# A change to a kernel

A Trainium2 kernel in Tile. Each change is traced through the code before it is run; then its result is given, and at the end why.

## The inputs

From the reference program:

~~~python
D_MODEL = 1024
BATCH = 1
SEQ = 256
DEPTH = 1
HEAD_DIM = 64
RMS_EPS = 1e-6
NEG_INF = -1e30
ATTN_SCALE = HEAD_DIM ** -0.5
POOL_WIDTH = 512
POOL_GROUPS = 4
POOL_GROUP_DIM = POOL_WIDTH // POOL_GROUPS
POOL_WINDOWS = (2, 4, 8, 16)
SWA_Q_HEADS = 8
SWA_KV_HEADS = 2
SWA_GROUP = SWA_Q_HEADS // SWA_KV_HEADS
SWA_WINDOW = 128
SWA_BLOCK = 128
SWA_WIDTH = SWA_Q_HEADS * HEAD_DIM
SWA_KV_WIDTH = SWA_KV_HEADS * HEAD_DIM
MOBA_HEADS = 8
MOBA_BLOCK = 256
MOBA_TOPK = 3
MOBA_Q_CHUNK = 64
MOBA_WIDTH = MOBA_HEADS * HEAD_DIM
N_BRANCH = 3
IN_SIZES = (POOL_WIDTH, POOL_WIDTH,
            SWA_WIDTH, SWA_KV_WIDTH, SWA_KV_WIDTH, SWA_WIDTH,
            MOBA_WIDTH, MOBA_WIDTH, MOBA_WIDTH, MOBA_WIDTH,
            N_BRANCH * D_MODEL)
IN_WIDTH = sum(IN_SIZES)
DEPTH_2 = 2
CHUNK = 64
LEFT_CHUNKS = 8
BAND_CHUNKS = LEFT_CHUNKS + 1
BAND = BAND_CHUNKS * CHUNK
MIX_WIDTH = D_MODEL
RWKV_WIDTH = MIX_WIDTH // 2
ATT_WIDTH = MIX_WIDTH - RWKV_WIDTH
DECAY_LORA = 64
def setup_inputs(seed=0):
    out = dict(first_inputs(seed))
    for name, value in second_inputs(seed + 1).items():
        if name != "x":
            out[name + "_2"] = value
    return out
def setup_inputs(seed=0):
    import zlib
    import numpy as np
    out = dict(_drawn_inputs(seed))
    spreads = {}
    factors = {'sink_logits': 8.0,
     'l0_a0_2': 3.565,
     'l0_k_k_2': 4.249,
     'l0_lnx_b_2': 6.618,
     'l1_pw1_b_2': 6.966,
     'l1_dw_b_2': 3.564,
     'l1_ln_b_2': 7.48,
     'l1_pw2_b_2': 4.721}
    for name, (base, spread) in spreads.items():
        noise = np.random.default_rng([zlib.crc32(name.encode()), seed]).standard_normal(out[name].shape)
        drawn = base * np.exp(spread * noise) if base else spread * noise
        out[name] = __import__('jax').numpy.asarray(drawn.astype(out[name].dtype))
    for name, factor in factors.items():
        out[name] = (out[name] * factor).astype(out[name].dtype)
    return out
~~~

## The kernel

This version passes the check below. Parts that the changes do not touch are left out, as marked.

~~~python
import math
from contextlib import ExitStack
import numpy as np
import concourse.bass as bass
import concourse.tile as tile
from concourse import mybir
from concourse._compat import with_exitstack
F32 = mybir.dt.float32
F32R = mybir.dt.float32r
BF16 = mybir.dt.bfloat16
AF = mybir.ActivationFunctionType
ALU = mybir.AluOpType
AX = mybir.AxisListType
P = 128
S = 256
KT = 8
NEG = -1e30
EXP_HALF = math.exp(-0.5)
IN1_BLOCKS = (
    list(range(18, 22)) + list(range(22, 26)) + list(range(26, 30)) + list(range(8, 12)) + [12, 13]
    + list(range(0, 8)) + list(range(14, 18)) + list(range(30, 34)) + list(range(34, 58))
)
IN2_BLOCKS = [4, 5, 6, 7, 12, 0, 1, 2, 3, 8, 9, 10, 11, 14, 15, 16, 17, 13] + list(range(18, 26))
NQ = 6
NWARM = 12
SWA_PERM = [0, 4, 1, 5, 2, 6, 3, 7]
PK = {}
_PK_FIELDS = [
    ("norm_g", 8), ("final_norm_g", 8), ("pool_scale", 4), ("sink", 8), ("l0_norm_mix", 8), ("mu", 14),
    ("w0", 4), ("a0", 4), ("k_k", 4), ("k_a", 4), ("r_k", 4), ("lnx_w", 4), ("lnx_b", 4),
    ("l0_norm_ffn", 8), ("l1_norm_mix", 8), ("pw1_b", 16), ("dw_b", 8), ("ln_w", 8), ("ln_b", 8),
    ("pw2_b", 8), ("l1_norm_ffn", 8), ("final_norm", 8), ("dw", 248), ("taps", 8 * 4 * NQ),
]
_o = 0
for _n, _w in _PK_FIELDS:
    PK[_n] = (_o, _w)
    _o += _w
NPK = _o
CS = {}
_CS_FIELDS = [
    ("ident", 128), ("bones", 128), ("reset", 256), ("mq", 128), ("mk", 128),
    ("mdT", 64), ("eye64", 64), ("eye16", 256), ("sel", 4), ("hs", 32), ("hb", 128), ("eye32", 32),
]
_o = 0
for _n, _w in _CS_FIELDS:
    CS[_n] = (_o, _w)
    _o += _w
NCS = _o
def _consts():
    p = np.arange(P)[:, None]
    c = np.zeros((P, NCS), np.float32)
    def put(name, value):
        o, w = CS[name]
        c[:, o:o + w] = value
    r = p % 64
    j = np.arange(64)[None, :]
    put("ident", np.eye(P))
    put("bones", p // 64 == np.arange(P)[None, :] // 64)
    put("reset", np.broadcast_to(np.arange(S)[None, :] % 64 != 0, (P, S)))
    upper = r < j
    same = r // 16 == j // 16
    put("mq", np.concatenate([-1.0 * (upper & ~same), 1.0 * (r <= j)], 1))
    put("mk", np.concatenate([1.0 * upper, 1.0 * (r <= j)], 1))
    put("mdT", 1.0 * (upper & same))
    put("eye64", r == j)
    put("eye16", np.eye(16).reshape(1, 256))
    put("eye32", np.arange(32)[None, :] == p % 32)
    put("sel", np.concatenate([p % 2 == 0, p % 2 == 1, p // 32 % 2 == 0, p // 32 % 2 == 1], 1))
    put("hs", np.arange(32)[None, :] == p // 64)
    put("hb", np.arange(P)[None, :] // 64 == p % 32)
    k = np.arange(S)[None, :]
    moba = np.where(k <= 128 + p, 0.0, NEG)
    swa = np.where((k <= 128 + p) & (k > p), 0.0, NEG)
    swa[:, 128:] = moba[:, 128:]
    inv = [np.broadcast_to(1.0 / np.minimum(np.arange(S) + 1, w), (P, S)) for w in (2, 4, 8, 16)]
    early = np.concatenate([moba, swa] + inv, 1).astype(np.float32)
    return c, early
def _blocks(w, blocks):
    k, n = w.shape
    a = w.reshape(k // P, P, n // P, P).transpose(2, 1, 0, 3)
    return a[blocks].reshape(len(blocks), P, -1)
def _chan(v):
    return v.reshape(-1, P).T
def layout(d):
    x = d["x"][0]
    out = {"xT": x.T.reshape(KT, P, S).transpose(1, 0, 2)}
    w_in = d["w_in"][0].copy()
    for base in (1024, 1792):
        w_in[:, base:base + 512] = d["w_in"][0][:, base:base + 512].reshape(1024, 8, 64)[:, SWA_PERM].reshape(1024, 512)
    w_b = d["w_proj_b"][0].reshape(8, 64, 1024)[SWA_PERM].reshape(512, 1024)
    proj = np.concatenate([_blocks(w, list(range(8))).reshape(8, P, 4, P)
                           for w in (d["w_proj_a"][0], w_b, d["w_proj_c"][0])], 2)
    proj = proj.reshape(4, 2, P, 12, P).transpose(0, 2, 1, 3, 4).reshape(4, P, 3, 1024)
    proj = proj.transpose(0, 2, 1, 3).reshape(12, P, 1024)
    wo = _blocks(d["l0_w_out_2"], list(range(8))).reshape(4, 2, P, 2, 4, P)
    wo = wo.transpose(3, 0, 2, 1, 4, 5).reshape(8, P, 1024)
    def down(w):
        a = _blocks(w, list(range(8))).reshape(8, P, 4, 1024)
        return a.transpose(0, 2, 1, 3).reshape(32, P, 1024)
    pw2 = d["l1_pw2_2"]
    tail = _blocks(pw2[512:], list(range(8))).reshape(4, 2, P, 512).transpose(0, 2, 1, 3).reshape(4, P, 1024)
    pw2 = np.concatenate([pw2[:512].reshape(4, P, 1024), tail], 0)
    glu = [b for m in range(8) for b in (m, m + 8)]
    out["wall"] = np.concatenate([
        _blocks(w_in, IN1_BLOCKS), proj, _blocks(d["w_out"][0], list(range(8))),
        _blocks(d["l0_w_in_2"], IN2_BLOCKS), wo,
        _blocks(d["l0_ffn_up_2"], list(range(32))), down(d["l0_ffn_down_2"]),
        _blocks(d["l1_pw1_2"], glu), pw2,
        _blocks(d["l1_ffn_up_2"], list(range(32))), down(d["l1_ffn_down_2"]),
    ], 0)
    pk = np.zeros((P, NPK), np.float32)
    def put(name, value):
        o, w = PK[name]
        pk[:, o:o + w] = value
    put("norm_g", _chan(d["norm_g"][0]))
    put("final_norm_g", _chan(d["final_norm_g"]))
    put("pool_scale", _chan(d["pool_scale"][0]))
    put("sink", np.broadcast_to(d["sink_logits"][0][SWA_PERM], (P, 8)))
    put("l0_norm_mix", _chan(d["l0_norm_mix_2"]))
    put("mu", _chan(d["l0_shift_mu_2"]))
    for n in ("w0", "a0", "k_k", "k_a", "r_k", "lnx_w", "lnx_b", "norm_ffn"):
        name = "l0_norm_ffn" if n == "norm_ffn" else n
        put(name, _chan(d[f"l0_{n}_2"]))
    for n in ("norm_mix", "pw1_b", "dw_b", "ln_w", "ln_b", "pw2_b", "norm_ffn"):
        name = f"l1_{n}" if n.startswith("norm") else n
        put(name, _chan(d[f"l1_{n}_2"]))
    put("final_norm", _chan(d["final_norm_2"]))
    put("dw", d["l1_dw_2"].T.reshape(KT, P, 31).transpose(1, 0, 2).reshape(P, 248))
    t = d["l1_dw_2"][:4 * NQ].reshape(NQ, 4, KT, 4, 32)
    put("taps", t.transpose(1, 4, 2, 0, 3).reshape(P, -1))
    out["pk"] = pk
    out["cst"], out["early"] = _consts()
    out["lora"] = np.concatenate([np.concatenate([d["l0_w2_2"], d["l0_a2_2"]], 0), d["l0_g2_2"]], 1)
    out["poolw"] = d["pool_w"][0].transpose(1, 0, 2).reshape(P, 512)
    rb = d["l0_rel_bias_2"][:, ::-1]
    rb = np.concatenate([np.repeat(rb[:, :1], 127, 1), rb, np.repeat(rb[:, -1:], 128, 1)], 1)
    out["rel"] = np.stack([rb[:, 127 - p:127 - p + S] for p in range(P)])
    return {k: np.ascontiguousarray(v) for k, v in out.items()}
IN_NAMES = ["xT", "wall", "pk", "cst", "early", "poolw", "lora", "rel"]
NUNITS = 264
DEPTH = 3
RAW = 2
class Weights:
    def __init__(self, nc, wall, raw, hl):
        self.nc, self.wall, self.raw, self.hl = nc, wall, raw, hl
        self.rawt = {}
        self.ready = {}
        self.loaded = 0
        self.n = 0
    def load(self, g):
        nc = self.nc
        while self.loaded <= min(g, NUNITS // RAW - 1):
            i = self.loaded
            t = self.raw.tile([P, RAW, 1024], F32, tag="raw", name=f"raw{i}")
            src = self.wall[i * RAW:(i + 1) * RAW].rearrange("g p f -> p g f")
            if i == 0:
                nc.sync.dma_start(t[:, 0, 0:512], src[:, 0, 0:512])
                nc.sync.dma_start(t[:, 0, 512:1024], src[:, 0, 512:1024])
                nc.sync.dma_start(t[:, 1], src[:, 1])
            elif i < 3:
                nc.sync.dma_start(t[:, 0], src[:, 0])
                nc.sync.dma_start(t[:, 1], src[:, 1])
            else:
                nc.sync.dma_start(t, src)
            self.rawt[i] = t
            self.loaded += 1
    def upto(self, u):
        nc = self.nc
        while self.n <= min(u, NUNITS - 1):
            n = self.n
            g, j = divmod(n, RAW)
            self.load(g)
            src = self.rawt[g][:, j, :]
            hi = self.hl.tile([P, 1024], F32R, tag="wh", name=f"wh{n}")
            lo = self.hl.tile([P, 1024], F32R, tag="wl", name=f"wl{n}")
            for a, b in ([(0, 512), (512, 1024)] if n < 2 else [(0, 1024)]):
                nc.scalar.activation(hi[:, a:b], src[:, a:b], AF.Copy)
                nc.vector.tensor_tensor(lo[:, a:b], src[:, a:b], hi.bitcast(F32)[:, a:b], op=ALU.subtract)
            self.ready[n] = (hi, lo)
            self.n += 1
    def get(self, u, ahead=DEPTH):
        self.upto(u + ahead)
        return self.ready.pop(u)
def drain(*gens):
    live = list(gens)
    while live:
        for g in list(live):
            if next(g, "end") == "end":
                live.remove(g)
@with_exitstack
def network(ctx: ExitStack, tc, xT, wall, pk, cst, early, poolw, lora, rel, out):
    nc = tc.nc
    V, A, G, T = nc.vector, nc.scalar, nc.gpsimd, nc.tensor
    keep = ctx.enter_context(tc.tile_pool(name="keep", bufs=1))
    rawp = ctx.enter_context(tc.tile_pool(name="rawp", bufs=3))
    hlp = ctx.enter_context(tc.tile_pool(name="hlp", bufs=DEPTH + 1))
    act = ctx.enter_context(tc.tile_pool(name="act", bufs=1))
    psm = ctx.enter_context(tc.tile_pool(name="psm", bufs=1, space=bass.MemoryType.PSUM))
    uid = [0]
    def nm(s):
        uid[0] += 1
        return f"{s}{uid[0]}"
    def s4(name, dt=F32):
        return act.tile([P, 4, S], dt, tag="s4", bufs=26, name=nm(name))
    def s1w(name):
        return act.tile([P, 288], F32, tag="s1", bufs=18, name=nm(name))
    def s1(name):
        return s1w(name)[:, :S]
    PS = {"mm": 3, "at": 3, "aux": 2}
    def psum(tag, name):
        return psm.tile([P, 512], F32, tag=tag, bufs=PS[tag], name=nm(name))
    def mmps(name):
        return psum("mm", name)[:, :S]
    pkt = keep.tile([P, NPK], F32, name="pkt")
    cs = keep.tile([P, NCS], F32, name="cs")
    xr = keep.tile([P, KT, S], F32, name="xr")
    eps = keep.tile([P, 4], F32, name="eps")
    ones = keep.tile([P, P], F32, name="ones")
    warm2 = keep.tile([P, 1], F32, name="warm2")
    V.memset(eps[:, 0:1], 1e-6)
    V.memset(eps[:, 1:2], 1e-5)
    V.memset(eps[:, 2:3], 64e-5)
    V.memset(eps[:, 3:4], 1e-12)
    W = Weights(nc, wall, rawp, hlp)
    A.activation(warm2, eps[:, 0:1], AF.Sqrt)
    warm = act.tile([P, 512], BF16, tag="s1", bufs=18, name="warm")
    V.memset(warm, 0.0)
    V.memset(ones, 1.0)
    nc.scalar.dma_start(pkt[:, 0:KT], pk[:, 0:KT])
    nc.sync.dma_start(xr[:, 0:2], xT[:, 0:2])
    nc.scalar.dma_start(xr[:, 2:4], xT[:, 2:4])
    W.load(0)
    nc.scalar.dma_start(xr[:, 4:8], xT[:, 4:8])
    W.load(1)
    nc.sync.dma_start(pkt[:, KT:], pk[:, KT:])
    W.load(2)
    nc.sync.dma_start(cs, cst)
    wps = psum("aux", "warm")
    for i in range(NWARM):
        T.matmul(wps, warm[:, :P], warm, start=True, stop=True)
    def par(name, i):
        o, _ = PK[name]
        return pkt[:, o + i:o + i + 1]
    def parw(name):
        o, w = PK[name]
        return pkt[:, o:o + w]
    def con(name):
        o, w = CS[name]
        return cs[:, o:o + w]
    ident = con("ident")
    def mm(ps, l, r, start, stop, **kw):
        T.matmul(ps, l, r, start=start, stop=stop, **kw)
    def split(h, l, src, gain=None):
        if gain is None:
            A.activation(h, src, AF.Copy)
            V.tensor_tensor(l, src, h.bitcast(F32), op=ALU.subtract)
        else:
            A.activation(h, src, AF.Copy, scale=gain)
            V.scalar_tensor_tensor(l, src, gain, h.bitcast(F32), op0=ALU.mult, op1=ALU.subtract)
    class Pair:
        def __init__(self, name, n=KT):
            self.h = [s4(name + "h", F32R) for _ in range(n // 4)]
            self.l = [s4(name + "l", F32R) for _ in range(n // 4)]
        def at(self, k):
            return self.h[k // 4][:, k % 4, :], self.l[k // 4][:, k % 4, :]
        def put(self, k, src, gain=None):
            h, l = self.at(k)
            split(h, l, src, gain)
    def tiles(ps, w, off, pair, kts, first, last, **kw):
        hi, lo = w
        for i, kt in enumerate(kts):
            wh = hi[:, (off + i) * P:(off + i + 1) * P]
            wl = lo[:, (off + i) * P:(off + i + 1) * P]
            xh, xl = pair.at(kt)
            st = first and i == 0
            sp = last and i == len(kts) - 1
            mm(ps, wh, xh, st, False, **kw)
            mm(ps, wh, xl, False, False, **kw)
            mm(ps, wl, xh, False, sp, **kw)
    class Norm:
        def __init__(self, eng=None):
            self.acc = None
            self.eng = eng or V
        def add(self, src, gain=None):
            g = 1.0 if gain is None else gain
            if self.acc is None:
                self.acc = s1("acc")
                A.activation(self.acc, src, AF.Square, scale=g)
            else:
                sq = s1("sq")
                A.activation(sq, src, AF.Square, scale=g)
                self.eng.tensor_tensor(self.acc, self.acc, sq, op=ALU.add)
        def total(self):
            ps = psum("aux", "ss")[:, :S]
            mm(ps, ones, self.acc, True, True)
            return ps
    last_sd = [None]
    def rsq(src, scale, epsi, name):
        sd = s1("sd")
        last_sd[0] = A.activation(sd, src, AF.Sqrt, scale=scale, bias=eps[:, epsi:epsi + 1]).ins
        R = s1(name)
        V.reciprocal(R, sd)
        return R
    def rsq_wide(parts, scale, epsi):
        ss = psum("aux", "ss")[:, 0:2]
        for b in range(2):
            for i, src in enumerate(parts):
                mm(ss[:, b:b + 1], src[:, b * P:(b + 1) * P], ones[:, 0:1], b == 0 and i == 0, i == len(parts) - 1,
                   skip_group_check=True)
        st = act.tile([P, 8], F32, tag="st", bufs=6, name=nm("st"))
        last_sd[0] = A.activation(st[:, 0:2], ss, AF.Sqrt, scale=scale, bias=eps[:, epsi:epsi + 1]).ins
        V.reciprocal(st[:, 2:4], st[:, 0:2])
        R = psum("aux", "R")[:, :S]
        for b in range(2):
            mm(R[:, b * P:(b + 1) * P], st[:, 2 + b:3 + b].to_broadcast([P, P]), ident, b == 0, True, skip_group_check=True)
        return R
    unit = [0]
    def nextw(ahead=DEPTH):
        unit[0] += 1
        return W.get(unit[0] - 1, ahead)
    def lin_steps(pair, done):
        ps = mmps("lin")
        w = nextw()
        for k in range(8):
            tiles(ps, (w[0][:, k * P:], w[1][:, k * P:]), 0, pair, [k], k == 0, k == 7)
            if k == 7:
                done(ps)
            yield
    def lin8(pair, tag="mm", ahead=DEPTH):
        ps = psum(tag, "lin")[:, :S]
        tiles(ps, nextw(ahead), 0, pair, range(8), True, True)
        return ps
    def evac(dst, pair, R, tag="mm"):
        V.tensor_tensor(dst, lin8(pair, tag), R, op=ALU.mult)
    def tokens(dst, src, n):
        for b in range(2):
            ps = psum("aux", "tok")
            for i in range(n):
                T.transpose(ps[:, i * P:(i + 1) * P], src[:, i, b * P:(b + 1) * P], ident)
            A.activation(dst[:, b, :n * P], ps[:, :n * P], AF.Copy)
    last_exp = [None]
    class Head:
        def __init__(self, q, k, vt, vo, e, mask, po, sink=None, done=None):
            self.__dict__.update(q=q, k=k, vt=vt, vo=vo, e=e, mask=mask, po=po, sink=sink, done=done)
            self.rows = slice(64 * e, 64 * e + 64)
        def scores(self):
            q, k, mask, sink, rows = self.q, self.k, self.mask, self.sink, self.rows
            ps = psum("at", "sc")
            mm(ps[:, 0:256], q[rows, 128:256], k[rows, :], True, True)
            mm(ps[:, 256:384], q[rows, 0:128], k[rows, 0:128], True, True)
            sm = act.tile([P, 384], F32, tag="sm", bufs=4, name=nm("sm"))
            st = act.tile([P, 8], F32, tag="st", bufs=6, name=nm("st"))
            init = NEG if sink is None else sink
            V.tensor_tensor_reduce(sm[:, 0:256], ps[:, 0:256], mask, scale=0.125, scalar=init,
                                   op0=ALU.add, op1=ALU.max, accum_out=st[:, 0:1])
            V.tensor_tensor_reduce(sm[:, 256:384], ps[:, 256:384], mask[:, 128:256], scale=0.125, scalar=init,
                                   op0=ALU.add, op1=ALU.max, accum_out=st[:, 1:2])
            V.tensor_scalar(st[:, 2:4], st[:, 0:2], -1.0, None, op0=ALU.mult)
# ... lines 359 to 367 left out
        def flip(self):
            pt = psum("at", "pt")
            for i in range(3):
                T.transpose(pt[:, i * P:(i + 1) * P], self.sm[:, i * P:(i + 1) * P], ident)
            self.pT = act.tile([P, 384], F32, tag="pT", bufs=3, name=nm("pT"))
            A.activation(self.pT, pt[:, 0:384], AF.Copy)
        def values(self):
            vt, pT, rows = self.vt, self.pT, self.rows
            vo = slice(self.vo, self.vo + 64)
            po = self.po()
            mm(po[rows, 128:256], vt[:, 0, vo], pT[:, 0:128], True, False)
            mm(po[rows, 128:256], vt[:, 1, vo], pT[:, 128:256], False, True)
            mm(po[rows, 0:128], vt[:, 0, vo], pT[:, 256:384], True, True)
            if self.done:
                self.done(po)
    def heads(specs, lag=1):
        hs = []
        n = len(specs)
        for i in range(n + lag + 1):
# ... lines 387 to 392 left out
            if i < n:
                hs.append(specs[i]())
                hs[i].scores()
                yield
    def pairs(q, k, vt, dst, kslot, vslot, mask, sink=None, lag=1, tag="at"):
        specs = []
        for pr in range(4):
            box = []
            def po(box=box):
                if not box:
                    box.append(psum(tag, "po"))
                return box[0]
            for e in range(2):
                def done(p, pr=pr):
                    A.activation(dst[:, pr, :], p[:, :S], AF.Copy)
                def make(pr=pr, e=e, po=po, done=done if e else None):
                    return Head(q[:, pr, :], k[:, kslot(pr), :], vt, vslot(pr, e), e, mask(pr, e), po,
                                sink=sink(pr, e) if sink else None, done=done)
# ... lines 411 to 419 left out
    cq, ck, cv = s4("cq"), s4("ck"), s4("cv")
    with tc.manual_schedule(engines={mybir.EngineType.PE}):
        first = [lin8(x1, t, 0) for t in ("mm", "mm")]
        first.append(lin8(x1, "mm", 1))
        sq = [s4("sq"), s4("sq")]
        for i in range(2):
            A.activation(sq[i], xr[:, 4 * i:4 * i + 4], AF.Square)
        V.tensor_tensor(sq[0], sq[0], sq[1], op=ALU.add)
# ... lines 428 to 453 left out
    def step(gen):
        for _ in range(3):
            next(gen, None)
# ... lines 457 to 477 left out
        src = ax[g][:, :16 + S]
# ... lines 479 to 491 left out
    for _ in swa:
# ... lines 493 to 515 left out
    g12 = keep.tile([P, KT], F32, name="g12")
    omu = keep.tile([P, 14], F32, name="omu")
    oma = keep.tile([P, 4], F32, name="oma")
# ... lines 519 to 553 left out
    RR = rsq(nb.total(), 1.0 / 1024, 3, "RR")
    Ra = s1("Ra")
    A.activation(Ra, na.total(), AF.Sqrt, scale=1.0 / 1024, bias=eps[:, 0:1])
# ... lines 557 to 562 left out
    def shifted(dst, block, ps):
        u, d = s1("sh"), s1w("dif")
        G.memset(d[:, 0:1], 0.0)
        V.tensor_tensor(u, ps, RR, op=ALU.mult)
        A.activation(d[:, 1:S + 1], u, AF.Copy, scale=par("mu", block))
        def rest():
            V.scalar_tensor_tensor(dst, u, omu[:, block:block + 1], d[:, 0:S], op0=ALU.mult, op1=ALU.add)
        return rest
# ... lines 571 to 575 left out
        sq = s1("sq")
        A.activation(sq, rk_[:, pr, :], AF.Square, scale=par("k_k", pr))
        mm(pn[32 * pr:32 * pr + 32, :], con("hs"), sq, True, True, tile_position=(0, 32 * pr))
# ... lines 579 to 598 left out
        mm(ps, con("hb")[q, :], rn[q, :], True, True, tile_position=(32 * pr, 0))
# ... lines 600 to 602 left out
    V.tensor_tensor(sw, cum, sw, op=ALU.subtract)
    A.activation(ei, cum, AF.Exp, scale=EXP_HALF)
    A.activation(sw, sw, AF.Exp, scale=-EXP_HALF)
    A.activation(cum, cum, AF.Exp, scale=-EXP_HALF)
# ... lines 607 to 609 left out
    def ara(pr):
        return ar[pr // 2].rearrange("p (a b) s -> p a b s", a=2)[:, pr % 2]
    for pr in range(4):
        V.tensor_tensor(ara(pr)[:, 0, :], kk[:, pr, :], sw[:, pr, :], op=ALU.mult)
    V.tensor_tensor(kk, kk, ag, op=ALU.mult)
    V.tensor_tensor(kk, kk, ei, op=ALU.mult)
    for pr in range(4):
        V.tensor_tensor(ara(pr)[:, 1, :], rr_[:, pr, :], cum[:, pr, :], op=ALU.mult)
    ends = keep.tile([P, 4, 4], F32, name="ends")
    V.tensor_copy(ends, cum.rearrange("p a (n t) -> p n a t", n=4)[:, :, :, 63])
    be, ka = kk, ei
    def half(e):
        return slice(64 * e, 64 * e + 64)
    def each():
        for pr in range(4):
            for e in range(2):
                yield pr, e, half(e)
    halves = (half(0), half(1))
    def b4(m, w):
        return m[:, None, :].to_broadcast([P, 4, w])
    def v64(t):
        return t.rearrange("p (a b) -> p a b", a=4)
    eye = con("eye64")
    turn = [0]
    def sps(name):
        turn[0] += 1
        return psum(("aux", "at")[turn[0] % 2], name)
    def stage(l, r, name, tag=None):
        ps = (psum(tag, name) if tag else sps(name))[:, :S]
        for pr, e, rows in each():
            mm(ps[rows, pr * 64:pr * 64 + 64], l(rows, pr), r(rows, pr), True, True)
        return ps
    def flat(t):
        return lambda rows, pr: t[rows, pr * 64:pr * 64 + 64]
    def plain(ps, name, eng="a"):
        t = s1(name)
        if eng == "a":
            A.activation(t, ps, AF.Copy)
        else:
            V.tensor_copy(t, ps)
        return t
    def plus_eye(ps, name):
        t = s1(name)
        V.tensor_tensor(v64(t), v64(ps), b4(eye, 64), op=ALU.add)
        return t
# ... lines 655 to 657 left out
    def QB(n):
        return qbs[n // 2][:, n % 2]
    def QK(n):
        return qks[n // 2][:, n % 2]
    def turn64(dst, src, r):
        if r.start == 0:
            T.transpose(dst, src, ident[r, r])
        else:
            mm(dst, src, ident[r, r], True, True)
    def chunk_tokens(dst, src, name):
        for n2 in range(2):
            ps = psum("at", name)
            for c in range(2):
                for pr, e, r in each():
                    n = n2 * 2 + c
                    turn64(ps[r, c * S + pr * 64:c * S + pr * 64 + 64], src[r, pr, n * 64:(n + 1) * 64], r)
            A.activation(dst[:, 2 * n2:2 * n2 + 2, :], ps.rearrange("p (a b) -> p a b", a=2), AF.Copy)
# ... lines 675 to 680 left out
        V.tensor_copy(X, con("eye16"))
# ... lines 682 to 690 left out
        so, _ = CS["sel"]
# ... lines 692 to 707 left out
    def kappas():
        for n in range(4):
            tk = slice(n * 64, (n + 1) * 64)
            pk_ = psum("mm", "pk")
            for pr, e, r in each():
                mm(pk_[r, pr * P:(pr + 1) * P], ka[r, pr, tk], ara(pr)[r, :, tk], True, True)
                if pr == 1 and e == 1:
                    yield
            V.tensor_tensor(QK(n).rearrange("p a b c -> p a (b c)"), pk_.rearrange("p (a b) -> p a b", a=4),
                            b4(con("mk"), P), op=ALU.mult)
            yield
    def keys():
        for i in range(4):
            yield from lin_steps(x2, lambda ps: V.tensor_tensor(ak[:, i, :], ps, RR, op=ALU.mult))
    def fill():
        gens = [keys(), kappas()]
        for _ in range(8):
# ... lines 725 to 747 left out
    def more(n):
        for _ in range(n):
            next(filler, None)
    for pr in range(4):
        A.activation(ag[:, pr, :], ag[:, pr, :], AF.Identity, scale=par("k_a", pr), bias=oma[:, pr:pr + 1])
    V.tensor_tensor(rk_, rk_, ag, op=ALU.mult)
    with tc.manual_schedule(engines={mybir.EngineType.PE}):
# ... lines 755 to 771 left out
            V.tensor_tensor(v64(t), pbv[:, :, 0:64], b4(con("mdT"), 64), op=ALU.mult)
# ... lines 773 to 777 left out
        def on(k):
            for _ in range(k):
                next(steps, None)
        on(8)
        V.tensor_tensor(ei, rk_, ei, op=ALU.mult)
# ... lines 783 to 797 left out
    gs = act.tile([P, 48], F32, tag="gs", bufs=1, name=nm("gs"))
# ... lines 799 to 801 left out
    def output(n):
        tk = slice(n * 64, (n + 1) * 64)
        py = psum("aux", "py")[:, :S]
        for pr in range(4):
            c = slice(pr * 64, pr * 64 + 64)
            for r in halves:
                mm(py[r, c], QK(n)[r, pr, 1, :], vt[r, n, c], True, False)
            if n:
                for r in halves:
                    mm(py[r, c], ara(pr)[r, 1, tk], Ss[n][r, c], False, False)
            for r in halves:
                mm(py[r, c], QB(n)[r, pr, 1, :], us[n][r, c], False, True)
            if pr % 2 == 1:
                more(1)
        g0, g1 = gs[:, n * 4:n * 4 + 4], gs[:, 16 + n * 4:20 + n * 4]
        V.reduce_sum(g0, v64(py), axis=AX.X)
        V.tensor_scalar(g0, g0, 1.0 / 64, None, op0=ALU.mult)
        yd, ysq = s1("yd"), s1("ysq")
        V.tensor_tensor(v64(yd), v64(py), g0[:, :, None].to_broadcast([P, 4, 64]), op=ALU.subtract)
        A.activation(ysq, yd, AF.Square)
        V.reduce_sum(g1, v64(ysq), axis=AX.X)
        last_sqrt[0] = A.activation(g1, g1, AF.Sqrt, scale=1.0 / 64, bias=eps[:, 2:3]).ins
        g2 = gs[:, 32 + n * 4:36 + n * 4]
        V.reciprocal(g2, g1)
        V.tensor_tensor(v64(yd), v64(yd), g2[:, :, None].to_broadcast([P, 4, 64]), op=ALU.mult)
        yds.append(yd)
    def finish(n):
        tk = slice(n * 64, (n + 1) * 64)
        pyT = psum("aux", "pyT")[:, :S]
        for pr, e, r in each():
            turn64(pyT[r, pr * 64:pr * 64 + 64], yds[n][r, pr * 64:pr * 64 + 64], r)
        yo = s1("yo")
        V.tensor_tensor(v64(yo), v64(pyT), parw("lnx_w")[:, :, None].to_broadcast([P, 4, 64]), op=ALU.mult)
        V.tensor_tensor(v64(yo), v64(yo), bon[:, :, tk], op=ALU.add)
        V.tensor_tensor(v64(yo), v64(yo), gg[:, :, tk], op=ALU.mult)
        A.activation(yw.h[0][:, :, tk], v64(yo), AF.Copy)
        V.tensor_tensor(yw.l[0][:, :, tk], v64(yo), yw.h[0].bitcast(F32)[:, :, tk], op=ALU.subtract)
    with tc.manual_schedule(engines={mybir.EngineType.PE}):
        ee, eet, eeti, e2i, wf = ({} for _ in range(5))
        NT = s4("nT")
# ... lines 842 to 855 left out
        for n in range(4):
            A.activation(NT[:, n, :], stage(flat(wf[n]), flat(x0t[:, n, :]), "nt"), AF.Copy, scale=-1.0)
            more(2)
        Ss, us = [None], []
        for n in range(4):
            tk = slice(n * 64, (n + 1) * 64)
            ST = Ss[n]
            pz = psum("at", "pz")[:, :S]
            for pr in range(4):
                c = slice(pr * 64, pr * 64 + 64)
                for r in halves:
                    mm(pz[r, c], QK(n)[r, pr, 0, :], vt[r, n, c], True, ST is None)
                if ST is not None:
                    for r in halves:
                        mm(pz[r, c], ara(pr)[r, 0, tk], ST[r, c], False, True)
            zz = plain(pz, "zz", "v")
            more(2)
            uu = plain(stage(flat(NT[:, n, :]), flat(zz), "uu", "at"), "uu", "v")
            us.append(uu)
            more(2)
            if n < 3:
                pS = psum("at", "pS")[:, :S]
                for pr in range(4):
                    c = slice(pr * 64, pr * 64 + 64)
                    for r in halves:
                        mm(pS[r, c], kat[r, n, c], vt[r, n, c], True, False)
                    for r in halves:
                        mm(pS[r, c], bet[r, n, c], uu[r, c], False, True)
                sn = s1("sn")
                prev = pS
                if ST is not None:
                    V.tensor_tensor(sn, pS, ST, op=ALU.add)
                    prev = sn
                V.tensor_tensor(v64(sn), v64(prev), ends[:, n, :, None].to_broadcast([P, 4, 64]), op=ALU.mult)
                Ss.append(sn)
                output(n)
                if n:
# ... lines 893 to 897 left out
    finish(3)
    V.reciprocal(Ra, Ra)
    for i in range(2):
        G.tensor_scalar(relw[i], relw[i], 8.0, None, op0=ALU.mult)
        G.memset(relw[i][0:64, :, 192:256], NEG)
    avt = s4("avt").rearrange("p (b c) s -> p b (c s)", b=2)
    oa = s4("oa")
    for m in range(KT):
        V.scalar_tensor_tensor(xr[:, m, :], xr[:, m, :], par("final_norm_g", m), Ra, op0=ALU.mult, op1=ALU.mult)
    def wo_steps():
        for m in range(KT):
            ps = mmps("wo")
            if m % 2 == 0:
                w = nextw()
            for k in range(4):
                i = (m % 2) * 4 + k
                tiles(ps, (w[0][:, i * P:], w[1][:, i * P:]), 0, yw, [k], k == 0, k == 3)
                if k == 3:
                    V.tensor_tensor(xr[:, m, :], ps, xr[:, m, :], op=ALU.add)
                yield
    wos = wo_steps()
    with tc.issue_after(last_sqrt[0]), tc.manual_schedule(engines={mybir.EngineType.PE}):
        tokens(avt, av, 4)
        for i, _ in enumerate(pairs(aq, ak, avt, oa, lambda pr: pr, lambda pr, e: pr * 128 + e * 64,
                                    lambda pr, e: relw[(2 * pr + e) // 4][:, (2 * pr + e) % 4, :], lag=2, tag="aux")):
            for _ in range((0, 6, 1)[i] if i < 3 else (2, 1, 1)[i % 3]):
                next(wos, None)
        for _ in wos:
# ... lines 926 to 929 left out
    x3 = Pair("x3")
    for m in range(KT):
        ps = mmps("wo")
        if m % 2 == 0:
            w3 = nextw()
        tiles(ps, w3, (m % 2) * 4, yw, range(4, 8), True, True)
        V.tensor_tensor(xr[:, m, :], ps, xr[:, m, :], op=ALU.add)
        x3.put(m, xr[:, m, :], par("l0_norm_ffn", m))
        n3.add(xr[:, m, :])
    def ffn(pair, norm, after):
        sd = Pair("sd", 32)
        R2 = None
        for f in range(32):
            ps = lin8(pair)
            r = s1("r")
            A.activation(r, ps, AF.Relu)
            sq = s1("s")
            V.tensor_tensor(sq, r, r, op=ALU.mult)
            h, l = sd.at(f)
            A.activation(h, r, AF.Square)
            V.tensor_tensor(l, sq, h.bitcast(F32), op=ALU.subtract)
            if f == 1:
                R = rsq(norm.total(), 1.0 / 1024, 0, "Rf")
                R2 = s1("R2")
                V.tensor_tensor(R2, R, R, op=ALU.mult)
        for m in range(KT):
            ps = mmps("dn")
            for q in range(4):
                tiles(ps, nextw(), 0, sd, range(q * 8, q * 8 + 8), q == 0, q == 3)
            t = s1("t")
            V.tensor_tensor(t, ps, R2, op=ALU.mult)
            V.tensor_tensor(xr[:, m, :], xr[:, m, :], t, op=ALU.add)
            after(m)
    n4 = Norm()
    x4 = Pair("x4")
    def after0(m):
        x4.put(m, xr[:, m, :], par("l1_norm_mix", m))
        n4.add(xr[:, m, :])
    ffn(x3, n3, after0)
    pmean = psum("aux", "pmean")[:, :S]
    cvt_ = [s4("cv"), s4("cv")]
    NPE = 4 * NQ
    turns = 0
    def dwc(m, t):
        o = PK["dw"][0] + m * 31 + t
        return pkt[:, o:o + 1]
    ahead = [lin8(x4), lin8(x4)]
    R4 = rsq(n4.total(), 1.0 / 1024, 0, "R4")
    for m in range(KT):
        pa, pg = ahead
        at, gt = s1("at"), s1("gt")
        V.tensor_tensor(gt, pg, R4, op=ALU.mult)
        V.tensor_tensor(at, pa, R4, op=ALU.mult)
        A.activation(gt, gt, AF.Sigmoid, bias=par("pw1_b", 8 + m))
        u = s1w("u")
        G.memset(u[:, 0:30], 0.0)
        V.scalar_tensor_tensor(u[:, 30:286], at, par("pw1_b", m), gt, op0=ALU.add, op1=ALU.mult)
        Sd = s4("S").rearrange("p a s -> p (a s)")[:, :NQ * P].rearrange("p (n c) -> p n c", c=32)
        V.tensor_tensor(Sd, con("eye32")[:, None, :].to_broadcast([P, 4 * NQ, 32]),
                        parw("taps")[:, m * 4 * NQ:(m + 1) * 4 * NQ, None].to_broadcast([P, 4 * NQ, 32]), op=ALU.mult)
        wide = S + 4 * NQ - 4
        Gs = []
        for g in range(4):
            t = s1w("G")
            Gs.append(t)
            for j in range(4):
                a, z = t[32 * j:32 * j + 32, :wide], u[32 * g:32 * g + 32, j:j + wide]
                turns += 1
                if turns % 8 == 0 or m == KT - 1 and turns % 2 == 0:
                    V.tensor_copy(a, z)
                else:
                    A.activation(a, z, AF.Copy)
        if m < KT - 1:
            ahead = [lin8(x4, "mm"), lin8(x4, "mm")]
        pc = psum("at", "pc")[:, :S]
        c0 = cvt_[m // 4][:, m % 4, :]
        for q in range(NQ):
            for g in range(4):
                r = slice(32 * g, 32 * g + 32)
                mm(pc[r, :], Sd[:, 4 * q + g, :], Gs[g][:, 4 * q:4 * q + S], q == 0, q == NQ - 1,
                   tile_position=(0, 32 * g))
        V.tensor_scalar(c0, u[:, NPE:NPE + S], dwc(m, NPE), par("dw_b", m), op0=ALU.mult, op1=ALU.add)
        for i in range(NPE + 1, 31):
            V.scalar_tensor_tensor(c0, u[:, i:i + S], dwc(m, i), c0, op0=ALU.mult, op1=ALU.add)
        V.tensor_tensor(c0, c0, pc, op=ALU.add)
        mm(pmean, ones, c0, m == 0, m == KT - 1)
    mean = s1("mean")
    A.activation(mean, pmean, AF.Copy, scale=1.0 / 1024)
    sqs = [s4("sq"), s4("sq")]
    for i in range(4):
        c2 = cvt_[i // 2][:, 2 * (i % 2):2 * (i % 2) + 2, :]
        s2 = sqs[i // 2][:, 2 * (i % 2):2 * (i % 2) + 2, :]
        V.tensor_tensor(c2, c2, mean[:, None, :].to_broadcast([P, 2, S]), op=ALU.subtract)
        A.activation(s2, c2, AF.Square)
    for i in range(2):
        V.tensor_tensor(sqs[i][:, 0:2, :], sqs[i][:, 0:2, :], sqs[i][:, 2:4, :], op=ALU.add)
    V.tensor_tensor(sqs[0][:, 0:2, :], sqs[0][:, 0:2, :], sqs[1][:, 0:2, :], op=ALU.add)
    pv = psum("aux", "pv")[:, :S]
    for i in range(2):
        mm(pv, ones, sqs[0][:, i, :], i == 0, i == 1)
    RL = rsq(pv, 1.0 / 1024, 1, "RL")
    with tc.issue_after(last_sd[0]):
        A.activation(act.tile([P, 8], F32, tag="st", bufs=6, name=nm("st"))[:, 0:1], eps[:, 0:1], AF.Silu)
    cp = Pair("cp")
    for m in range(KT):
        c0 = cvt_[m // 4][:, m % 4, :]
        V.tensor_tensor(c0, c0, RL, op=ALU.mult)
        A.activation(c0, c0, AF.Silu, scale=par("ln_w", m), bias=par("ln_b", m))
        cp.put(m, c0)
    n5 = Norm()
    x5 = Pair("x5")
    banks = [psum(t, "pw2") for t in ("at", "at", "at", "mm")]
    def region(m):
        return banks[m // 2][:, (m % 2) * S:(m % 2) * S + S]
    for k in range(4):
        w = nextw()
        for m in range(KT):
            tiles(region(m), (w[0][:, m * P:(m + 1) * P], w[1][:, m * P:(m + 1) * P]), 0, cp, [k],
                  k == 0 and m % 2 == 0, False, skip_group_check=True)
    for m in range(KT):
        if m % 2 == 0:
            w3 = nextw()
        tiles(region(m), w3, (m % 2) * 4, cp, range(4, 8), False, True, skip_group_check=True)
        if m % 2 == 1:
            for j in (m - 1, m):
                V.scalar_tensor_tensor(xr[:, j, :], region(j), par("pw2_b", j), xr[:, j, :], op0=ALU.add, op1=ALU.add)
                x5.put(j, xr[:, j, :], par("l1_norm_ffn", j))
                n5.add(xr[:, j, :])
    n6 = Norm()
    ys = [s4("y") for _ in range(2)]
    squares = []
    def after1(m):
        V.tensor_scalar(ys[m // 4][:, m % 4, :], xr[:, m, :], par("final_norm", m), None, op0=ALU.mult)
        if m < KT - 1:
            n6.add(xr[:, m, :])
        else:
            squares.append(s1("sq"))
            A.activation(squares[0], xr[:, m, :], AF.Square)
    ffn(x5, n5, after1)
    R6 = rsq_wide([n6.acc] + squares, 1.0 / 1024, 0)
    for i in range(4):
        y = ys[i // 2][:, 2 * (i % 2):2 * (i % 2) + 2, :]
        V.tensor_tensor(y, y, R6[:, None, :].to_broadcast([P, 2, S]), op=ALU.mult)
        nc.sync.dma_start(out[:, 2 * i:2 * i + 2], y)
def kernel(**inputs):
    import concourse.bacc as _bacc
    import concourse.tile as _tile
    from concourse.bass_utils import run_bass_kernel_spmd as _run
    laid = layout({k: np.asarray(v) for k, v in inputs.items()})
    nc = _bacc.Bacc("TRN2", target_bir_lowering=False, num_devices=1)
    arrays, args = {}, []
    for name in IN_NAMES:
        a = laid[name]
        arrays[f"in_{name}_dram"] = a
        args.append(nc.dram_tensor(f"in_{name}_dram", a.shape, mybir.dt.from_np(a.dtype), kind="ExternalInput").ap())
    args.append(nc.dram_tensor("out_0_dram", (P, KT, S), F32, kind="ExternalOutput").ap())
    with _tile.TileContext(nc) as tc:
        network(tc, *args)
    r = _run(nc, [arrays], core_ids=[0])
    got = r.results[0]["out_0_dram"]
    return np.ascontiguousarray(got.transpose(1, 0, 2).reshape(KT * P, S).T)[None]
~~~

## The check

Each version is built for the chip and then run in the instruction-level simulator with its race detector on. The run must end, and the outputs must be finite and agree with the reference within bounds. A version can fail by a data race, a semaphore race, a deadlock, NaN or inf, wrong values, a read of memory that it has not written, or a refusal by the build. The simulator fills memory that was never written with NaN and refuses most reads of bytes that still belong to an earlier tile. Tile gives a tile its slot at its first write; tiles of one tag take their slots in the order in which the code first writes them, while other ready work may be reordered; a deadlock over slots is found when the kernel is built.

## Change 1, to the kernel above

~~~diff
--- before.py
+++ after.py
@@ -29,7 +29,7 @@
     ("norm_g", 8), ("final_norm_g", 8), ("pool_scale", 4), ("sink", 8), ("l0_norm_mix", 8), ("mu", 14),
     ("w0", 4), ("a0", 4), ("k_k", 4), ("k_a", 4), ("r_k", 4), ("lnx_w", 4), ("lnx_b", 4),
     ("l0_norm_ffn", 8), ("l1_norm_mix", 8), ("pw1_b", 16), ("dw_b", 8), ("ln_w", 8), ("ln_b", 8),
-    ("pw2_b", 8), ("l1_norm_ffn", 8), ("final_norm", 8), ("dw", 248), ("taps", 8 * 4 * NQ),
+    ("pw2_b", 8), ("l1_norm_ffn", 8), ("final_norm", 8), ("dw", 248),
 ]
 _o = 0
 for _n, _w in _PK_FIELDS:
@@ -39,7 +39,7 @@
 CS = {}
 _CS_FIELDS = [
     ("ident", 128), ("bones", 128), ("reset", 256), ("mq", 128), ("mk", 128),
-    ("mdT", 64), ("eye64", 64), ("eye16", 256), ("sel", 4), ("hs", 32), ("hb", 128), ("eye32", 32),
+    ("mdT", 64), ("eye64", 64), ("eye16", 256), ("sel", 4), ("hs", 32), ("hb", 128),
 ]
 _o = 0
 for _n, _w in _CS_FIELDS:
@@ -64,7 +64,6 @@
     put("mdT", 1.0 * (upper & same))
     put("eye64", r == j)
     put("eye16", np.eye(16).reshape(1, 256))
-    put("eye32", np.arange(32)[None, :] == p % 32)
     put("sel", np.concatenate([p % 2 == 0, p % 2 == 1, p // 32 % 2 == 0, p // 32 % 2 == 1], 1))
     put("hs", np.arange(32)[None, :] == p // 64)
     put("hb", np.arange(P)[None, :] // 64 == p % 32)
@@ -127,7 +126,10 @@
     put("final_norm", _chan(d["final_norm_2"]))
     put("dw", d["l1_dw_2"].T.reshape(KT, P, 31).transpose(1, 0, 2).reshape(P, 248))
     t = d["l1_dw_2"][:4 * NQ].reshape(NQ, 4, KT, 4, 32)
-    put("taps", t.transpose(1, 4, 2, 0, 3).reshape(P, -1))
+    diag = np.zeros((4, 32, KT, NQ, 4, 32), np.float32)
+    for c in range(32):
+        diag[:, c, :, :, :, c] = t[..., c].transpose(1, 2, 0, 3)
+    out["taps"] = diag.reshape(P, KT, -1)
     out["pk"] = pk
     out["cst"], out["early"] = _consts()
     out["lora"] = np.concatenate([np.concatenate([d["l0_w2_2"], d["l0_a2_2"]], 0), d["l0_g2_2"]], 1)
@@ -136,7 +138,7 @@
     rb = np.concatenate([np.repeat(rb[:, :1], 127, 1), rb, np.repeat(rb[:, -1:], 128, 1)], 1)
     out["rel"] = np.stack([rb[:, 127 - p:127 - p + S] for p in range(P)])
     return {k: np.ascontiguousarray(v) for k, v in out.items()}
-IN_NAMES = ["xT", "wall", "pk", "cst", "early", "poolw", "lora", "rel"]
+IN_NAMES = ["xT", "wall", "pk", "cst", "early", "poolw", "lora", "rel", "taps"]
 NUNITS = 264
 DEPTH = 3
 RAW = 2
@@ -188,7 +190,7 @@
             if next(g, "end") == "end":
                 live.remove(g)
 @with_exitstack
-def network(ctx: ExitStack, tc, xT, wall, pk, cst, early, poolw, lora, rel, out):
+def network(ctx: ExitStack, tc, xT, wall, pk, cst, early, poolw, lora, rel, taps, out):
     nc = tc.nc
     V, A, G, T = nc.vector, nc.scalar, nc.gpsimd, nc.tensor
     keep = ctx.enter_context(tc.tile_pool(name="keep", bufs=1))
@@ -966,74 +968,127 @@
         x4.put(m, xr[:, m, :], par("l1_norm_mix", m))
         n4.add(xr[:, m, :])
     ffn(x3, n3, after0)
-    pmean = psum("aux", "pmean")[:, :S]
-    cvt_ = [s4("cv"), s4("cv")]
+    psf = psum("aux", "half")[:, :S]
+    cs_ = [s4("cv"), s4("cv")]
     NPE = 4 * NQ
     turns = 0
+    def conv(m):
+        return cs_[m // 4][:, m % 4, :]
     def dwc(m, t):
         o = PK["dw"][0] + m * 31 + t
         return pkt[:, o:o + 1]
-    ahead = [lin8(x4), lin8(x4)]
-    R4 = rsq(n4.total(), 1.0 / 1024, 0, "R4")
-    for m in range(KT):
-        pa, pg = ahead
-        at, gt = s1("at"), s1("gt")
-        V.tensor_tensor(gt, pg, R4, op=ALU.mult)
-        V.tensor_tensor(at, pa, R4, op=ALU.mult)
-        A.activation(gt, gt, AF.Sigmoid, bias=par("pw1_b", 8 + m))
-        u = s1w("u")
-        G.memset(u[:, 0:30], 0.0)
-        V.scalar_tensor_tensor(u[:, 30:286], at, par("pw1_b", m), gt, op0=ALU.add, op1=ALU.mult)
-        Sd = s4("S").rearrange("p a s -> p (a s)")[:, :NQ * P].rearrange("p (n c) -> p n c", c=32)
-        V.tensor_tensor(Sd, con("eye32")[:, None, :].to_broadcast([P, 4 * NQ, 32]),
-                        parw("taps")[:, m * 4 * NQ:(m + 1) * 4 * NQ, None].to_broadcast([P, 4 * NQ, 32]), op=ALU.mult)
-        wide = S + 4 * NQ - 4
-        Gs = []
-        for g in range(4):
-            t = s1w("G")
-            Gs.append(t)
-            for j in range(4):
-                a, z = t[32 * j:32 * j + 32, :wide], u[32 * g:32 * g + 32, j:j + wide]
-                turns += 1
-                if turns % 8 == 0 or m == KT - 1 and turns % 2 == 0:
-                    V.tensor_copy(a, z)
-                else:
-                    A.activation(a, z, AF.Copy)
-        if m < KT - 1:
-            ahead = [lin8(x4, "mm"), lin8(x4, "mm")]
-        pc = psum("at", "pc")[:, :S]
-        c0 = cvt_[m // 4][:, m % 4, :]
-        for q in range(NQ):
+    Sd = {}
+    def load_taps(m):
+        t = s4("S").rearrange("p a s -> p (a s)")[:, :NQ * P]
+        nc.sync.dma_start(t, taps[:, m])
+        Sd[m] = t.rearrange("p (n c) -> p n c", c=32)
+    load_taps(0)
+    load_taps(1)
+    sums = [None]
+    first_sum = [True]
+    def token_sums(col, src):
+        if sums[0] is None:
+            sums[0] = psum("aux", "sums")[:, 0:4]
+        for b in range(2):
+            mm(sums[0][:, col + b:col + b + 1], src[:, b * P:(b + 1) * P], ones[:, 0:1], first_sum[0], False,
+               skip_group_check=True)
+            first_sum[0] = False
+    sq2 = s4("sq")
+    sq1 = [s1("sq"), s1("sq")]
+    def centre(i):
+        c2 = cs_[i // 2][:, 2 * (i % 2):2 * (i % 2) + 2, :]
+        if i < 2:
+            V.tensor_tensor(c2, c2, origin[:, None, :].to_broadcast([P, 2, S]), op=ALU.subtract)
+        if i == 0:
+            A.activation(sq2[:, 0:2, :], c2, AF.Square)
+        else:
+            A.activation(sq2[:, 2:4, :], c2, AF.Square)
+            V.tensor_tensor(sq2[:, 0:2, :], sq2[:, 0:2, :], sq2[:, 2:4, :], op=ALU.add)
+    with tc.manual_schedule(engines={mybir.EngineType.PE}):
+        ahead = [lin8(x4), lin8(x4)]
+        R4 = rsq(n4.total(), 1.0 / 1024, 0, "R4")
+        origin = s1("origin")
+        for m in range(KT):
+            pa, pg = ahead
+            at, gt = s1("at"), s1("gt")
+            V.tensor_tensor(gt, pg, R4, op=ALU.mult)
+            V.tensor_tensor(at, pa, R4, op=ALU.mult)
+            A.activation(gt, gt, AF.Sigmoid, bias=par("pw1_b", 8 + m))
+            u = s1w("u")
+            G.memset(u[:, 0:30], 0.0)
+            V.scalar_tensor_tensor(u[:, 30:286], at, par("pw1_b", m), gt, op0=ALU.add, op1=ALU.mult)
+            wide = S + 4 * NQ - 4
+            Gs = []
             for g in range(4):
-                r = slice(32 * g, 32 * g + 32)
-                mm(pc[r, :], Sd[:, 4 * q + g, :], Gs[g][:, 4 * q:4 * q + S], q == 0, q == NQ - 1,
-                   tile_position=(0, 32 * g))
-        V.tensor_scalar(c0, u[:, NPE:NPE + S], dwc(m, NPE), par("dw_b", m), op0=ALU.mult, op1=ALU.add)
-        for i in range(NPE + 1, 31):
-            V.scalar_tensor_tensor(c0, u[:, i:i + S], dwc(m, i), c0, op0=ALU.mult, op1=ALU.add)
-        V.tensor_tensor(c0, c0, pc, op=ALU.add)
-        mm(pmean, ones, c0, m == 0, m == KT - 1)
-    mean = s1("mean")
-    A.activation(mean, pmean, AF.Copy, scale=1.0 / 1024)
-    sqs = [s4("sq"), s4("sq")]
-    for i in range(4):
-        c2 = cvt_[i // 2][:, 2 * (i % 2):2 * (i % 2) + 2, :]
-        s2 = sqs[i // 2][:, 2 * (i % 2):2 * (i % 2) + 2, :]
-        V.tensor_tensor(c2, c2, mean[:, None, :].to_broadcast([P, 2, S]), op=ALU.subtract)
-        A.activation(s2, c2, AF.Square)
-    for i in range(2):
-        V.tensor_tensor(sqs[i][:, 0:2, :], sqs[i][:, 0:2, :], sqs[i][:, 2:4, :], op=ALU.add)
-    V.tensor_tensor(sqs[0][:, 0:2, :], sqs[0][:, 0:2, :], sqs[1][:, 0:2, :], op=ALU.add)
-    pv = psum("aux", "pv")[:, :S]
-    for i in range(2):
-        mm(pv, ones, sqs[0][:, i, :], i == 0, i == 1)
-    RL = rsq(pv, 1.0 / 1024, 1, "RL")
-    with tc.issue_after(last_sd[0]):
-        A.activation(act.tile([P, 8], F32, tag="st", bufs=6, name=nm("st"))[:, 0:1], eps[:, 0:1], AF.Silu)
+                t = s1w("G")
+                Gs.append(t)
+                for j in range(4):
+                    a, z = t[32 * j:32 * j + 32, :wide], u[32 * g:32 * g + 32, j:j + wide]
+                    turns += 1
+                    if turns % 8 == 0 or m == KT - 1 and turns % 2 == 0:
+                        V.tensor_copy(a, z)
+                    else:
+                        A.activation(a, z, AF.Copy)
+            c0 = conv(m)
+            A.activation(c0, u[:, NPE:NPE + S], AF.Identity, scale=dwc(m, NPE), bias=par("dw_b", m))
+            for i in range(NPE + 1, 31):
+                V.scalar_tensor_tensor(c0, u[:, i:i + S], dwc(m, i), c0, op0=ALU.mult, op1=ALU.add)
+            if m >= 4:
+                V.tensor_tensor(c0, c0, origin, op=ALU.subtract)
+            if m < KT - 1:
+                ahead = [lin8(x4, "mm"), lin8(x4, "mm")]
+            if 1 <= m <= 4:
+                mm(psf, ones, conv(m - 1), m == 1, m == 4)
+                if m == 4:
+                    A.activation(origin, psf, AF.Copy, scale=1.0 / 512)
+            elif m >= 5:
+                token_sums(0, conv(m - 1))
+            if m == 5:
+                centre(0)
+            if m == 6:
+                centre(1)
+            if m == KT - 1:
+                centre(2)
+                A.activation(sq1[0], conv(6), AF.Square)
+                for i in range(2):
+                    token_sums(2, sq2[:, i, :])
+                token_sums(2, sq1[0])
+            pc = psum("at", "pc")[:, :S]
+            for q in range(NQ):
+                for g in range(4):
+                    r = slice(32 * g, 32 * g + 32)
+                    mm(pc[r, :], Sd[m][:, 4 * q + g, :], Gs[g][:, 4 * q:4 * q + S], q == 0, q == NQ - 1,
+                       tile_position=(0, 32 * g))
+            if m < KT - 2:
+                load_taps(m + 2)
+            V.tensor_tensor(c0, c0, pc, op=ALU.add)
+        busy = psum("at", "busy")[:, :S]
+        def idle(n):
+            for _ in range(n):
+                mm(busy, x4.h[0][:, 0, :P], x4.h[0][:, 0, :], True, True)
+        idle(6)
+        A.activation(sq1[1], conv(7), AF.Square)
+        token_sums(0, conv(7))
+        token_sums(2, sq1[1])
+        st = act.tile([P, 8], F32, tag="st", bufs=6, name=nm("st"))
+        A.activation(st[:, 0:2], sums[0][:, 0:2], AF.Square, scale=1.0 / 1024)
+        V.scalar_tensor_tensor(st[:, 2:4], sums[0][:, 2:4], 1.0 / 1024, st[:, 0:2], op0=ALU.mult, op1=ALU.subtract)
+        sd = A.activation(st[:, 2:4], st[:, 2:4], AF.Sqrt, bias=eps[:, 1:2]).ins
+        with tc.issue_after(sd):
+            A.activation(act.tile([P, 8], F32, tag="st", bufs=6, name=nm("st"))[:, 0:1], eps[:, 0:1], AF.Silu)
+        V.reciprocal(st[:, 4:6], st[:, 2:4])
+        V.scalar_tensor_tensor(st[:, 6:8], sums[0][:, 0:2], -1.0 / 1024, st[:, 4:6], op0=ALU.mult, op1=ALU.mult)
+        idle(8)
+        RL = psum("aux", "RL").rearrange("p (a s) -> p a s", a=2)
+        for i in range(4):
+            mm(RL[:, i // 2, (i % 2) * P:(i % 2 + 1) * P], st[:, 4 + i:5 + i].to_broadcast([P, P]), ident, i == 0, i == 3,
+               skip_group_check=True)
+        idle(16)
     cp = Pair("cp")
     for m in range(KT):
-        c0 = cvt_[m // 4][:, m % 4, :]
-        V.tensor_tensor(c0, c0, RL, op=ALU.mult)
+        c0 = conv(m)
+        V.tensor_tensor(c0, c0, RL[:, 0, :], op=ALU.mult)
+        V.tensor_tensor(c0, c0, RL[:, 1, :], op=ALU.add)
         A.activation(c0, c0, AF.Silu, scale=par("ln_w", m), bias=par("ln_b", m))
         cp.put(m, c0)
     n5 = Norm()
~~~

### Trace

1. The hunks, in order.
 a. `_PK_FIELDS` loses `taps`; `_CS_FIELDS` loses `eye32` and its `put`. `pkt` and `cs` shrink.
 b. `layout` builds `diag` of shape (4, 32, KT, NQ, 4, 32) and stores `out["taps"]` as (P, KT, 768).
 c. `IN_NAMES` and `network` gain `taps`.
 d. After `ffn(x3, n3, after0)`: `psf` (tag aux) replaces `pmean`; `cs_` replaces `cvt_`; `load_taps` brings `Sd` by DMA (tag s4); `token_sums` (aux, 4 columns), `sq2` (s4), `sq1` (s1) and `centre` are new.
 e. The convolution loop goes under a manual PE schedule. `origin` (s1) is new, is subtracted from `c0` for m >= 4, and is written from `psf` at m == 4.
 f. After the loop: `busy` (at), the moments in `st`, and `RL` (aux) made by four matmuls.
 g. The `cp` loop multiplies by `RL[:, 0, :]` and adds `RL[:, 1, :]`.

2. Hunks a and b: does the tap layout keep its meaning? `t` has axes (q, j, kt, g, c). `t[..., c].transpose(1, 2, 0, 3)` has axes (j, kt, q, g). `diag[:, c, :, :, :, c]` has axes (j, kt, q, g). Partition 32j + c and column (4q + g)·32 + c hold tap 4q + j of channel 128·kt + 32g + c. That is what the removed product of `eye32` and `taps` gave. `diag` begins as zeros, so the off-diagonal entries are written. The row length is 6·4·32 = 768 = `NQ * P`, and the s4 tile sliced to 768 of 1024 floats fits. The shapes agree.

3. Hunk c: the position of the argument. `IN_NAMES` ends in "rel", "taps"; the signature ends in `rel, taps, out`; `args.append` adds the output last. The names line up.

4. Tag s4: do the early `load_taps(0)` and `load_taps(1)` exhaust 26 slots? While the down projection runs, `sd` holds 16 slots and `x4` 4. The two tap tiles make 22, and the two `cs_` tiles, first written by the Identity activation, come later. `load_taps(m + 2)` follows the matmuls of `Sd[m]`, and its DMA writes a new tile. `cp` and `x5` come after `sd` has no more readers. The tag is not exhausted by these lines.

5. Tag aux, two slots. First writes in code order: `ss` from `n4.total()`, `psf` at m = 1, `sums` at m = 5, `RL` after the loop. `ss` ends with the Sqrt of `rsq`. `psf` is last read by `A.activation(origin, psf, ...)` at m = 4. At m = 5 `sums` takes a slot, and `RL` takes the other. No cycle here.

6. Accumulation in `sums`. The first matmul, at m = 5 with col 0 and b 0, has start True; every later one has start False. The PSUM page of the Trainium skill says a matmul without `first_mm` overwrites where the bit is clear and adds where it is set. Columns 1, 2 and 3 are clear after the first start, so their first matmuls overwrite and later ones add. `RL` with `i == 0` as the only start works the same way over four disjoint column blocks. Both idioms hold.

7. Which channels do the sums cover? Column 0 gets conv(4) at m = 5, conv(5) at m = 6, conv(6) at m = 7, and conv(7) after the loop. Tiles 0 to 3 are left out, and after `centre(0)` and `centre(1)` their sum over 512 channels is zero, because `origin` is meant to be their mean. Squares: `sq2` covers tiles 0 to 5, `sq1[0]` tile 6, `sq1[1]` tile 7. The algebra is sound if `origin` has its value at each use.

8. Who writes `origin` before each use? The tile is named by `origin = s1("origin")`, which writes nothing. Trips of the loop:
 - m = 0: `if m >= 4` is false; neither psf branch runs.
 - m = 1, 2, 3: `mm(psf, ones, conv(m - 1), m == 1, m == 4)` adds tiles 0, 1, 2. `origin` is not touched.
 - m = 4: the Identity activation writes `c0`, six `scalar_tensor_tensor` run (i = 25 to 30), then `V.tensor_tensor(c0, c0, origin, op=ALU.subtract)` is issued. Only afterwards in the same trip come `mm(psf, ones, conv(3), False, True)` and `A.activation(origin, psf, AF.Copy, scale=1.0 / 512)`.
 So the code's first access to `origin` is a read.

9. Could the framework put the write in front of that read? Dependencies are tracked from the accesses as the code makes them. A read followed by a write is a write-after-read, so the activation would have to wait for the subtraction rather than precede it. Moreover the slot is given at the first write, and at the read `origin` has had none. No other line writes the tile: `centre` only reads it, and the s1 tag has only `[:, :S]` slices of fresh tiles. The read at m = 4 therefore takes bytes that `origin` has not written: unfilled ones, or an earlier s1 tile's. This holds on every schedule.

10. For m = 5, 6, 7 and for `centre(0)` and `centre(1)`, the activation at m = 4 stands earlier in code, so those reads are served. Only tile 4 suffers.

11. Remaining places. `busy` (at) is written by repeated start/stop matmuls and never read; its operand `x4.h[0]` is complete. `pc` has three slots. `GpSimd` touches only `u` in SBUF. The variance step has one PSUM input and one SBUF input on VectorE, which is legal. `RL[:, 1, :]` is written by i = 2 and 3 before the `cp` loop reads it. In the manual PE order the matmul on conv(m - 1) follows the `pc` matmuls of trip m - 1, so it needs nothing later in that order.

12. Weighing: slots, taps, sums and `RL` close. The subtraction at m = 4 reads `origin` ahead of its only write, with certainty. Whether it shows as a refused read or as NaN in tile 4, the read itself is met first. The forecast is a failure by a read of memory that was never written.

Verdict before the run: it reads memory that it has not written, or goes out of bounds (chance of passing: 3 in 100).

### Result

The version read memory that it had not written, or went out of bounds.

~~~text
RuntimeError: Attempt to read data for sbuf tensor origin725_7899 (id: 868) accessed memory that's potentially conflicting with
  - G753_8165 (line 208, id: 900)
~~~

## Trying a fix

Step 8 found this fault: `origin725_7899` (id 868) is the `origin` that the subtraction at m = 4 reads before its write. By the name count, `G753_8165` (id 900, allocated at line 208) is trip 2's tile at g = 2. The subtraction must follow the activation.

~~~diff
--- before.py
+++ after.py
@@ -1034,6 +1034,4 @@
             for i in range(NPE + 1, 31):
                 V.scalar_tensor_tensor(c0, u[:, i:i + S], dwc(m, i), c0, op0=ALU.mult, op1=ALU.add)
-            if m >= 4:
-                V.tensor_tensor(c0, c0, origin, op=ALU.subtract)
             if m < KT - 1:
                 ahead = [lin8(x4, "mm"), lin8(x4, "mm")]
@@ -1044,4 +1042,6 @@
             elif m >= 5:
                 token_sums(0, conv(m - 1))
+            if m >= 4:
+                V.tensor_tensor(c0, c0, origin, op=ALU.subtract)
             if m == 5:
                 centre(0)
~~~

At m = 4 the activation that fills `origin` now precedes its first read, so Tile orders the read after the write. The sum in `psf` needs only tiles 0 to 3, so no cycle arises, and no tile is added. `token_sums` still meets tile 4 one trip later, already shifted. The remaining risk is a fault that the refused read hid, such as the `sums` group, whose matmuls all have stop False. A pass is likely. Chance of passing: 88 in 100.

The patched version passed the check.

The pass confirms that the read of `origin` below its write closes the fault and that `sums`, feared in the forecast, passes as written; the patched version was not run on a chip. The patch cures the fault and adds only the order needed at m = 4. It gives up no part of the change. The subtraction could equally stand after `V.tensor_tensor(c0, c0, pc, op=ALU.add)`, still in the same trip.

## Why change 1 failed

The rule comes from the stated check and the code: a tile must be written, in program order, before it is read. The removed `mean` was safe because its activation preceded its reads.

The result on a chip would be wrong too: by the code, tile 4 would subtract other bytes instead of the mean of tiles 0 to 3.

The trace in hindsight. Steps 8 and 9 decided it, by tracing trip m = 4 and finding the read ahead of the only write. Step 9 has one false clause: "the s1 tag has only `[:, :S]` slices of fresh tiles". `s1w` hands out whole 288-column tiles for `u` and the G tiles, and `warm` is a 512-column BF16 tile there. Step 10's "Only tile 4 suffers" holds of the reads of `origin` alone: tile 4 enters `token_sums` and `centre(2)`, so `RL`, and with it every tile in the `cp` loop, would be wrong. The message settles the doubt left open in step 12: a refused read, not NaN. The tap layout, the sums and `RL`, which steps 2, 6, 7 and 11 closed, stand unchanged in the patched version, which passed.

To carry over. When a value made inside an unrolled loop is also used there, run the trips by hand up to and including the one that produces it, and check that no use comes before its write.
